# A change to a kernel

A Trainium2 kernel in raw Bass. Each change is traced through the code before it is run; then its result is given, and at the end why.

## The inputs

From the reference program:

~~~python
D_MODEL = 1024
BATCH = 1
SEQ = 512
DEPTH = 1
MIX_WIDTH = D_MODEL
ATTN_WIDTH = D_MODEL // 2
GDN_WIDTH = MIX_WIDTH - ATTN_WIDTH
DIFF_HEAD_DIM = 128
DIFF_QK_DIM = DIFF_HEAD_DIM // 2
DIFF_HEADS = ATTN_WIDTH // DIFF_HEAD_DIM
ATTN_BLOCK = 128
GDN_HEAD_DIM = 128
GDN_HEADS = GDN_WIDTH // GDN_HEAD_DIM
CONV_WIDTH = 4
GDN_CHUNK = 64
IN_COLS = 3 * ATTN_WIDTH + 4 * GDN_WIDTH + 2 * GDN_HEADS
N_KEYS = 128
N_EXPERTS = N_KEYS * N_KEYS
PEER_HEADS = 8
PEER_TOPK = 16
PEER_KEY_DIM = 256
PEER_HALF = PEER_KEY_DIM // 2
PEER_BLOCK = 128
MOD_CHUNKS = 6
NORM_EPS = 1e-6
NEG_INF = -1e30
kernel_name = "hymba_diffattn_gdn_peer_layer"
_drawn_inputs = setup_inputs
def setup_inputs(seed: int = 0) -> dict:
    key = jax.random.key(seed)
    ks = jax.random.split(key, 24)
    D = D_MODEL
    def nrm(k, shape, scale):
        return jax.random.normal(k, shape, jnp.float32) * scale
    dt = jnp.exp(jax.random.uniform(ks[10], (DEPTH, GDN_HEADS), jnp.float32,
                                    minval=math.log(1e-3), maxval=math.log(1e-1)))
    return {
        "x": nrm(ks[0], (BATCH, SEQ, D), 1.0),
        "c": nrm(ks[1], (BATCH, D), 1.0),
        "w_mod": nrm(ks[2], (DEPTH, D, MOD_CHUNKS * D), 0.5 * D ** -0.5),
        "b_mod": nrm(ks[3], (DEPTH, MOD_CHUNKS * D), 0.01),
        "pre_mix_gain": 1.0 + nrm(ks[4], (DEPTH, D), 0.02),
        "post_mix_gain": 1.0 + nrm(ks[5], (DEPTH, D), 0.02),
        "pre_ffn_gain": 1.0 + nrm(ks[6], (DEPTH, D), 0.02),
        "post_ffn_gain": 1.0 + nrm(ks[7], (DEPTH, D), 0.02),
        "w_in": nrm(ks[8], (DEPTH, D, IN_COLS), D ** -0.5),
        "conv_w": nrm(ks[9], (DEPTH, CONV_WIDTH, 3 * GDN_WIDTH), CONV_WIDTH ** -0.5),
        "a_log": jnp.log(jax.random.uniform(ks[11], (DEPTH, GDN_HEADS), jnp.float32,
                                             minval=1.0, maxval=16.0)),
        "dt_bias": dt + jnp.log(-jnp.expm1(-dt)),
        "lambda_q1": nrm(ks[12], (DEPTH, DIFF_QK_DIM), 0.1),
        "lambda_k1": nrm(ks[13], (DEPTH, DIFF_QK_DIM), 0.1),
        "lambda_q2": nrm(ks[14], (DEPTH, DIFF_QK_DIM), 0.1),
        "lambda_k2": nrm(ks[15], (DEPTH, DIFF_QK_DIM), 0.1),
        "attn_norm_gain": 1.0 + nrm(ks[16], (DEPTH, DIFF_HEAD_DIM), 0.02),
        "gdn_norm_gain": 1.0 + nrm(ks[17], (DEPTH, GDN_HEAD_DIM), 0.02),
        "w_out": nrm(ks[18], (DEPTH, MIX_WIDTH, D), MIX_WIDTH ** -0.5),
        "w_query": nrm(ks[19], (DEPTH, D, PEER_HEADS * PEER_KEY_DIM), D ** -0.5),
        "sub_keys": nrm(ks[20], (DEPTH, PEER_HEADS, 2, N_KEYS, PEER_HALF), PEER_HALF ** -0.5),
        "expert_down": nrm(ks[21], (DEPTH, N_EXPERTS, D), D ** -0.5),
        "expert_up": nrm(ks[22], (DEPTH, N_EXPERTS, D), D ** -0.5),
    }
def setup_inputs(seed=0):
    import zlib
    import numpy as np
    out = dict(_drawn_inputs(seed))
    spreads = {}
    factors = {'post_ffn_gain': 8.0, 'lambda_q2': 4.591, 'gdn_norm_gain': 3.018}
    for name, (base, spread) in spreads.items():
        noise = np.random.default_rng([zlib.crc32(name.encode()), seed]).standard_normal(out[name].shape)
        drawn = base * np.exp(spread * noise) if base else spread * noise
        out[name] = __import__('jax').numpy.asarray(drawn.astype(out[name].dtype))
    for name, factor in factors.items():
        out[name] = (out[name] * factor).astype(out[name].dtype)
    return out
~~~

## The kernel

This version passes the check below. Parts that the changes do not touch are left out, as marked.

~~~python
import math
from contextlib import ExitStack
import concourse.bass as bass
from concourse import mybir
F32 = mybir.dt.float32
F32R = mybir.dt.float32r
BF16 = mybir.dt.bfloat16
I32 = mybir.dt.int32
U32 = mybir.dt.uint32
ALU = mybir.AluOpType
ACT = mybir.ActivationFunctionType
AX_X = mybir.AxisListType.X
P = 128
D = 1024
SEQ = 512
KD = D // P
NB = SEQ // P
H = 4
HD = 128
QK = 64
CH = 64
NCH = SEQ // CH
EPS = 1e-6
# ... lines 24 to 29 left out
T_VA, T_Z, T_KQ, T_GDN, T_OUT, T_QUERY = 0, 4, 8, 16, 28, 36
SLOT0 = T_KQ + 2
# ... lines 32 to 35 left out
RAW = 4
SPLIT = 2
AHEAD = RAW + 2
WSLOT = 4
BEST = [9 + 24 * b for b in range(NB)]
NG = NB - 1
TD = NG * P
ROWS = 8
PICKS = PH * TOPK
APICK = 8
MGROUP = 32
DOWN_BANK = (6, 7, 4, 5)
GATE_TILE = 116
# ... lines 49 to 54 stand in the diff
    return (3 * half + r % 2, r // 2) if r < 16 else (3 * half + 2, r - 16)
def build(nc, x, c, mod_tiles, mod_bias_col, gain_cols, in_tiles,
          ba_w, conv_col, a_log, dt_bias, lambdas, head_gain_cols, out_tiles, query_tiles, keys_t,
          expert_tiles, out):
    act_dram = nc.dram_tensor("act_scratch", (N_TILES, P, SEQ), F32).ap()
    gate_flat = nc.dram_tensor("gate_scratch", (CELLS + NG * P * PICKS,), F32).ap()
    gate_dram = gate_flat[0:CELLS].rearrange("(n p t) -> n p t", n=N_TILES, p=P)
    x1_dram = nc.dram_tensor("x1_scratch", (NB, P, D), F32).ap()
    with ExitStack() as ctx:
        def sem(name):
            return ctx.enter_context(nc.semaphore(name))
# ... lines 66 to 74 left out
        ident = at("ident", [P, P], F32)
        acol = at("acol", [P, 2, KD], F32)
        bcol = at("bcol", [P, 2, KD], F32)
# ... lines 78 to 83 left out
        gate_m = at("gate_m", [P, D], F32)
        gate_f = at("gate_f", [P, D], F32)
        raw = at("raw", [P, RAW, D], F32)
        whi = at("whi", [P, SPLIT, D], F32R)
        wlo = at("wlo", [P, SPLIT, D], F32R)
        acts = cursor[0]
        act_hi = at("act_hi", [P, KD, SEQ], F32R)
        act_lo = at("act_lo", [P, KD, SEQ], F32R)
        phase = cursor[0]
        xn = at("xn", [P, NB, D], F32)
        kbeg = at("kbeg", [P, NB, 512], F32, phase)
        kdec = at("kdec", [P, NB, 512], F32)
        modx = at("modx", [P, 4, D], F32, phase)
        l2r = at("l2r", [P, 8, SEQ], F32, phase)
        modr = at("modr", [P, 8, D], F32)
        cursor[0] -= 4 * D * 4
        onat = at("onat", [P, NB, D], F32, cursor[0] - 4 * D * 4)
        xs2 = at("xs2", [P, NB, D], F32, cursor[0] - 4 * D * 4)
# ... lines 102 to 104 left out
        osq = at("osq", [P, NB * D], F32, kq)
# ... lines 106 to 109 left out
        qkvT = at("qkvT", [P, 12, SEQ], F32)
# ... lines 111 to 116 left out
        bias = at("bias", [P, 2, 512], F32, t_base)
# ... lines 118 to 121 left out
        wk = at("wk", [P, 4, 512], F32, t_base + 2 * 512 * 4)
        vbeta = at("vbeta", [P, NB, 512], F32, after_t)
        c_row = at("c_row", [P, D], F32, after_t + D * 4)
# ... lines 125 to 154 left out
        eps_t = small[:, 0:1]
        ssq = small[:, 4:8]
        rstd = small[:, 8:12]
        ssq2 = small[:, 32:40]
        asm = small[:, 40:52].rearrange("p (s v) -> p s v", s=2)
        rx = small[:, 56:60]
# ... lines 161 to 175 left out
        bank = [ctx.enter_context(nc.psum_tensor(f"bank{i}", [P, 512], F32)) for i in range(8)]
# ... lines 177 to 181 left out
        modz = [at(f"modz{i}", [P, D], F32, base + 4096 * (i % 2))
                for i, base in enumerate(b for b in (va_at, k_at, t_base, t_base + 4 * SEQ * 4 * 2)
                                         for _ in range(2))]
        modf = at("modf", [P, 8, D], F32, phase + 32 * 1024)
        zeros = at("zeros", [P, NB * SEQ], F32, kq)
        cursor[0] = phase + 64 * 1024
        whi4 = at("whi4", [P, WSLOT, D], F32R)
        wlo4 = at("wlo4", [P, WSLOT, D], F32R)
# ... lines 190 to 210 left out
        a_in = at("a_in", [P, RAW, TD], F32)
        g_in = at("g_in", [P, RAW, TD], F32)
# ... lines 213 to 220 left out
        rows = at("rows", [P, ROWS, D], F32, phase + 32 * 1024)
        x1 = at("x1", [P, NB, D], F32, late)
        yo = at("yo", [P, NB, D], F32)
        ysp = at("ysp", [P, D], F32)
        csp = at("csp", [P, P], F32)
        tokcol = small[:, 60:64]
        s_raw = [sem(f"raw_landed{i}") for i in range(RAW)]
        s_hi = sem("split_hi_ready")
        s_lo = sem("split_lo_ready")
        s_used = sem("split_used")
        s_x = sem("x_landed")
# ... lines 232 to 235 left out
        s_modl += [sem(f"mod_then_gates_landed{i}") for i in range(4)]
        s_modu = sem("mod_used")
        s_pool = sem("pool_consts")
        s_xij = sem("masks_made")
        s_cc = sem("c_silu")
        s_cols = sem("mod_columns_read")
        s_ssq = sem("sum_of_squares")
        s_msq = sem("mean_square")
# ... lines 244 to 249 stand in the diff
        s_hfo = sem("odd_h_float")
        s_hhi = sem("h_hi")
        s_hlo = sem("h_lo")
        s_conv = sem("conv_done")
        s_silu = sem("silu_done")
        s_kq = sem("attn_kq_copied")
        s_nat = sem("natural_tiles_copied")
        s_ba = sem("ba_done")
# ... lines 258 to 362 left out
        def raw_wait(eng, n):
            eng.wait_ge(s_raw[n % RAW], 16 * (n // RAW + 1))
        block = ctx.enter_context(nc.Block())
        @block.sync
        def _(sp):
            dq = sp.dma_start
            dq(c_row[:], c.partition_broadcast(P)).then_inc(s_crow, 16)
            for b in range(NB):
                dq(xn[:, b, :], x[b]).then_inc(s_x, 16)
            for dst, src in [(gaincol[:], gain_cols), (modbcol[:], mod_bias_col), (baw[:], ba_w)]:
                dq(dst, src).then_inc(s_c, 16)
            def load_mod(m):
                if m == 16:
                    sp.wait_ge(s_xT, KD)
                if 8 <= m < 16:
                    sp.wait_ge(s_modu, m - 7)
                if 20 <= m < 24:
                    sp.wait_ge(s_modu, m - 3)
                if m == 24:
                    sp.wait_ge(s_av, H * NB)
                if 26 <= m < 40:
                    sp.wait_ge(s_uw, NB)
                if 32 <= m < 40:
                    sp.wait_ge(s_modu, m - 7)
                dst, landed, _ = mod_slot(m)
                dq(dst, mod_tiles[m]).then_inc(landed, 16)
            def load_raw(n, src):
                if n >= RAW:
                    sp.wait_ge(s_lo, n - RAW + 1)
# ... lines 392 to 409 stand in the diff
            sp.wait_ge(s_zm, 1)
            for q in range(TD * P // (NB * SEQ)):
                dq(gate_cells[:, q * NB * SEQ:(q + 1) * NB * SEQ], zeros[:]).then_inc(s_zst, 16)
            for m in range(24, 32):
                load_mod(m)
            for n in range(4, 8):
                load_raw(T_OUT + n, out_tiles[n])
                for m in range(2 * n + 24, 2 * n + 26):
                    load_mod(m)
            sp.wait_ge(s_on, NB)
            for b in range(NB):
                dq(xn[:, b, :], x[b]).then_inc(s_xr, 16)
            for n in range(4):
                load_raw(T_QUERY + n, query_tiles[n])
            for b in range(NB):
                sp.wait_ge(s_x1[b], 1)
                dq(x1_dram[b], xn[:, b, :]).then_inc(s_x1o, 16)
            sp.wait_ge(s_hlo, 2 * KD)
            sp.wait_ge(s_x1o, 16 * NB)
            dq(keys[:], keys_t).then_inc(s_key, 16)
            for n in range(4, 16):
                load_raw(T_QUERY + n, query_tiles[n])
            for n in range(AHEAD):
                load_raw(T_DOWN + n, expert_tiles[n])
            def down_tiles(t0, count):
                with sp.Fori(0, count // 4) as i:
                    for j in range(4):
# ... lines 437 to 439 left out
                        sp.wait_ge(s_lo, t + (T_DOWN + AHEAD - RAW + 1))
                        slot = (T_DOWN + AHEAD + j) % RAW
                        dq(raw[:, slot, :], expert_tiles[t + AHEAD]).then_inc(s_raw[slot], 16)
# ... lines 443 to 446 left out
            for m in range(40, N_MOD):
                load_mod(m)
# ... lines 449 to 454 left out
            for r in range(RAW):
# ... lines 456 to 459 left out
            def up_tile(t, j, raw_more, gates_more):
                slot = (T_UP + AHEAD + j) % RAW
                if raw_more:
                    sp.wait_ge(s_lo, t + (T_UP + AHEAD - RAW + 1))
                    dq(raw[:, slot, :], expert_tiles[t + (N_TILES + AHEAD)]).then_inc(s_raw[slot], 16)
                if gates_more:
                    sp.wait_ge(s_cf, t + RAW)
                    gates_in(t + 2 * RAW - 1, (j + RAW - 1) % RAW)
            for r in range(RAW - 1):
                sp.wait_ge(s_cf, r + 1)
                gates_in(r + RAW, r)
# ... lines 471 to 475 left out
            for t in range(N_TILES - 8, N_TILES):
                up_tile(t, t % 4, t + AHEAD < N_TILES, t + 2 * RAW - 1 < N_TILES)
# ... lines 478 to 482 left out
        def _(pool):
            g = nc.gpsimd
            g.memset(ident[:], 0.0)
            g.memset(ones[:], 1.0)
            g.memset(small[:, 0:1], EPS)
# ... lines 488 to 498 left out
            g.affine_select(out=ident[:], in_=ident[:], compare_op=ALU.not_equal, fill=1.0, base=0,
                            pattern=[[-1, P]], channel_multiplier=1).then_inc(s_pool, 1)
            def lo(n, j):
                pool.wait_ge(s_hi, n + 1)
                g.tensor_tensor(wlo[:, j % SPLIT, :], raw[:, j % RAW, :],
                                whi[:, j % SPLIT, :].bitcast(F32), ALU.subtract).then_inc(s_lo, 1)
            def lows(t0, t1):
                with pool.Fori(0, (t1 - t0) // RAW) as i:
                    for j in range(RAW):
# ... lines 508 to 514 stand in the diff
            for t in range(NB):
                q = qkvT[:, 0:H, t * P:(t + 1) * P]
                last = g.tensor_tensor(q, q, by_head(egT[:, t, :]), ALU.mult)
            last.then_inc(s_qg, 1)
            pool.wait_ge(s_uw, NB)
            for c in range(NCH - 1):
                pool.wait_ge(s_st, c + 1)
                g.tensor_tensor(by_head(carried), by_head(state[:]),
                                g_last[:, 4 * c:4 * c + 4].unsqueeze(2).to_broadcast([P, H, P]),
# ... lines 524 to 531 left out
            lows(T_OUT, T_QUERY)
            pool.wait_ge(s_xr, 16 * NB)
            for b in (0, 2):
                pool.wait_ge(s_yg, b // 2 + 1)
                g.tensor_tensor(xn[:, b, :], xn[:, b, :], xs2[:, b, :], ALU.add).then_inc(s_x1[b], 1)
            lows(T_QUERY, T_DOWN)
            for n in range(T_DOWN, T_DOWN + 2):
                pool.wait_ge(s_hi, n + 1)
                g.tensor_tensor(wlo4[:, n % WSLOT, :], raw[:, n % RAW, :],
                                whi4[:, n % WSLOT, :].bitcast(F32), ALU.subtract).then_inc(s_lo, 1)
# ... lines 542 to 585 left out
        def _(act):
            sc = nc.scalar
            def hi(n):
                raw_wait(act, n)
                if n >= T_DOWN:
                    sc.copy(whi4[:, n % WSLOT, :], raw[:, n % RAW, :]).then_inc(s_hi, 1)
                    return
                if n >= SPLIT:
                    act.wait_ge(s_used, n - SPLIT + 1)
# ... lines 595 to 642 stand in the diff
            def kq_copy(n):
                act.wait_ge(s_used, n + 1)
                h = (n - T_KQ) // 2
                dst, scale = (qaT, QK ** -0.5) if (n - T_KQ) % 2 else (kaT, 1.0)
                sc.mul(dst[:, h, :], bank[n % 2][:], scale).then_inc(s_kq, 1)
            hi(T_KQ + 2)
            kq_copy(T_KQ)
            hi(T_KQ + 3)
            kq_copy(T_KQ + 1)
# ... lines 652 to 654 left out
            sc.activation(g16(G_BETA), g16(G_BETA), ACT.Exp, scale=-1.0)
            sc.activation(g16(G_SP), g16(G_AY), ACT.Exp, scale=-1.0)
            sc.activation(alog4, alog4, ACT.Exp)
            sc.drain()
            sc.activation(g16(G_SP), g16(G_SP), ACT.Ln, bias=1.0).then_inc(s_lame, 1)
            def exps(i):
                act.wait_ge(s_mx, i + 1)
                n = (i % NB + 1) * P
                for m in range(2):
                    last = sc.activation(pr[:, i % 2, m, 0:n], pr[:, i % 2, m, 0:n], ACT.Exp,
                                         bias=asm[:, i % 2, 2 + m:3 + m],
                                         accum_out=asm[:, i % 2, 4 + m:5 + m])
                last.then_inc(s_ex, 1)
            def copy_t(i):
# ... lines 669 to 672 left out
                sc.copy(pT[:, i % 2, 0:n], bank[6][:, 0:n]).then_inc(s_ptc, 1)
            for s in range(T_OUT - SLOT0):
                hi(SLOT0 + s + 2)
# ... lines 676 to 681 left out
                if s in (10, 14):
                    g = (s - 10) // 4
                    act.wait_ge(s_conv, 4 * g + 4)
                    sc.activation(qkvT[:, 4 * g:4 * g + 4, :], qkvT[:, 4 * g:4 * g + 4, :],
# ... lines 686 to 689 left out
                    for n in range(4 * g, 4 * g + 4):
                        sc.activation(l2r[:, n, :], qkvT[:, n, :], ACT.Square).then_inc(s_sq, 1)
            for n in range(8):
                act.wait_ge(s_l2, n + 1)
                sc.activation(l2r[:, L2_ORDER[n], :], bank[SUM_BANK[n]][:], ACT.Ln,
                              bias=eps_t).then_inc(s_l2r, 1)
            def inverse_norm(n):
                act.wait_ge(s_l2r, n + 1)
                r = l2r[:, L2_ORDER[n], :]
                sc.activation(r, r, ACT.Exp, scale=-0.5).then_inc(s_l2e, 1)
            for n in range(4):
                inverse_norm(n)
            for t in range(NB):
                act.wait_ge(s_du[0], t + 1)
                sc.activation(LM[:, t, :], LM[:, t, :], ACT.Exp, scale=-1.0).then_inc(s_de, 1)
# ... lines 705 to 715 left out
            for t in range(NB):
                act.wait_ge(s_LT, t + 1)
                sc.copy(LT[:, t, :], bank[t][:]).then_inc(s_LTc, 1)
                act.wait_ge(s_t1, t + 1)
                sc.copy(TT[:, t, :], bank[4 + t][:]).then_inc(s_td, 1)
            act.wait_ge(s_conv, 12)
            def silu_v(h):
                last = sc.activation(qkvT[:, 8 + h, :], qkvT[:, 8 + h, :], ACT.Silu)
                if h == H - 1:
                    last.then_inc(s_silu, 1)
            for k in range(1, 6):
                for t in range(NB):
# ... lines 728 to 731 left out
                    sc.copy(PM[:, t, :], bank[t % 2][:]).then_inc(s_pc, 1)
                    if n in V_STEPS:
                        silu_v(V_STEPS.index(n))
                    if 2 <= n < 4 * NB + 2:
                        m = n - 2
                        act.wait_ge(s_tr, m + 1)
                        sc.copy(TT[:, m % NB, :], bank[4 + m % 2][:]).then_inc(s_tc, 1)
            for t in range(NB):
# ... lines 740 to 742 left out
                sc.copy(u[:, t, :], bank[2 * (t % 2)][:])
                sc.copy(wT[:, t, :], bank[2 * (t % 2) + 1][:]).then_inc(s_uwc, 1)
            def gate_copy(g):
                act.wait_ge(s_gsp, g + 1)
                for half in range(2):
                    last = sc.copy((gate_m, gate_f)[g][:, half * 512:(half + 1) * 512],
                                   bank[GATE_BANK[g] + half][:])
                last.then_inc(s_gate, 1)
            def head_squares(b, g0):
                for g in range(g0, g0 + H):
                    last = sc.activation(TT[:, b, (g % H) * HD:(g % H + 1) * HD],
                                         onat[:, b, g * HD:(g + 1) * HD], ACT.Square,
                                         accum_out=o_ms[:, 8 * b + g:8 * b + g + 1])
# ... lines 756 to 761 left out
            for c in range(NCH):
# ... lines 763 to 765 left out
                sc.copy(onat[r, t, 512:1024], bank[2 + c % 2][r, :]).then_inc(s_oc, 1)
# ... lines 767 to 769 left out
                if c == 1:
                    act.wait_ge(s_ams, 1)
                    sc.activation(heads(0), heads(0), ACT.Sqrt).then_inc(s_asq, 1)
                if c >= 2 and c % 2 == 0 or c == NCH - 1:
# ... lines 774 to 776 left out
                    sc.activation(rows, rows, ACT.Sqrt).then_inc(s_omr, 1)
            for k in range(KD):
                if k in (4, 6):
                    hi(T_OUT + k // 2)
                act.wait_ge(s_oT, k + 1)
                g = hgain[:, k // 4:k // 4 + 1]
                sc.activation(act_hi[:, k, :], bank[6 + k % 2][:], ACT.Identity, scale=g).then_inc(s_ohi, 1)
            def y_square(b, half):
                return sc.activation(osq[:, (2 * b + half) * 512:(2 * b + half + 1) * 512],
                                     bank[4 * half + b][:], ACT.Square,
                                     accum_out=ssq2[:, 2 * b + half:2 * b + half + 1])
            for n in range(T_OUT + 4, T_OUT + 6):
                hi(n)
            for b in range(NB):
                y_square(b, 0)
            for n in range(T_OUT + 6, T_QUERY):
                hi(n)
            for b in range(NB + 1):
                if b < NB:
                    if b < NB - 1:
                        act.wait_ge(s_yb, b + 1)
                    else:
                        act.wait_ge(s_used, T_QUERY)
                    y_square(b, 1).then_inc(s_yq, 1)
                if b >= 1:
                    act.wait_ge(s_ym, b)
                    sc.activation(rstd[:, b - 1:b], rstd[:, b - 1:b], ACT.Sqrt).then_inc(s_yr, 1)
            def x1_square(b):
                act.wait_ge(s_x1[b], 1)
# ... lines 806 to 812 stand in the diff
                act.wait_ge(s_rx, b // 2 + 1)
                sc.mul(xs2[:, b, :], xn[:, b, :], rx[:, b:b + 1]).then_inc(s_xs, 1)
            x1_square(0)
            x1_square(1)
            hi(T_QUERY)
            x1_square(2)
            x1_sqrt(0)
            x1_square(3)
            x1_sqrt(1)
            x1_scale(2)
            hi(T_QUERY + 1)
            shifted(1, hfl2)
            for n in range(16):
                act.wait_ge(s_used, T_QUERY + n + 1)
                if n >= 2:
                    act.wait_ge(s_qs, n - 1)
                sc.copy(qTs[:, n % 2, :], bank[n % 4][:]).then_inc(s_qT, 1)
                hi(T_QUERY + n + 2)
            def hi_of_down(i, j, t0):
                n = T_DOWN + 3 + t0 + j
                act.wait_ge(s_raw[n % RAW], i * 16 + 16 * (n // RAW + 1))
                sc.copy(whi4[:, n % WSLOT, :], raw[:, n % RAW, :]).then_inc(s_hi, 1)
            def gelu_of(i, j, t0, guarded=True):
                act.wait_ge(s_used, i * 4 + (T_DOWN + t0 + j + 1))
# ... lines 837 to 848 left out
            hi(T_DOWN + 2)
# ... lines 850 to 860 left out
            def round_coef(t, j):
                act.wait_ge(s_cf, t + 1)
                sc.copy(chi[:, j % WSLOT, :], coef[:, j % WSLOT, :]).then_inc(s_chi, 1)
# ... lines 864 to 868 left out
            def up_ahead(t, i, j, more):
                if more:
                    act.wait_ge(s_used, t + T_UP)
                    round_coef(t + 3, j + 3)
                    n = T_UP + 3 + j
                    act.wait_ge(s_raw[n % RAW], i * 16 + 16 * (n // RAW + 1))
                    sc.copy(whi4[:, n % WSLOT, :], raw[:, n % RAW, :]).then_inc(s_hi, 1)
# ... lines 876 to 879 left out
            def out_square(b):
                for half in range(2):
                    w = slice(half * 512, (half + 1) * 512)
                    last = sc.activation(yo[:, b, w], ysp[:, w] if b == NG else bank[2 * b + half][:],
                                         ACT.Square, accum_out=ssq2[:, 2 * b + half:2 * b + half + 1])
                return last
            for n in range(NB + 1):
                if n < NB:
# ... lines 888 to 890 left out
                    elif b < NG - 1:
                        act.wait_ge(s_yb, NB - 1 + b + 1)
                    else:
                        act.wait_ge(s_used, T_ALL)
                    out_square(b).then_inc(s_yq, 1)
                if n >= 1:
                    b = FINISH[n - 1]
                    act.wait_ge(s_ym, NB + n)
                    sc.activation(rstd[:, b:b + 1], rstd[:, b:b + 1], ACT.Sqrt).then_inc(s_yr, 1)
        @block.tensor
        def _(pe):
            mm = nc.tensor.matmul
            def split_wait(n):
                pe.wait_ge(s_lo, n + 1)
            def column_tile(slot, out_bank, h_low=None, whi=whi, wlo=wlo):
                for k in range(KD):
                    if h_low is not None:
                        pe.wait_ge(s_hlo, h_low + k + 1)
                    w = slice(k * P, (k + 1) * P)
                    mm(out_bank[:], whi[:, slot, w], act_hi[:, k, :], start=(k == 0), stop=False)
                    mm(out_bank[:], whi[:, slot, w], act_lo[:, k, :], start=False, stop=False)
                    last = mm(out_bank[:], wlo[:, slot, w], act_hi[:, k, :], start=False,
                              stop=(k == KD - 1))
                last.then_inc(s_used, 1)
            def natural_tile(slot, q, banks, block_done=None):
                for b in range(NB):
                    for kk in range(2):
                        k = 2 * q + kk
                        w = slice(kk * 512, (kk + 1) * 512)
                        a = slice(b * P, (b + 1) * P)
                        mm(banks[b][:], act_hi[:, k, a], whi[:, slot, w], start=(k == 0), stop=False)
                        mm(banks[b][:], act_hi[:, k, a], wlo[:, slot, w], start=False, stop=False)
                        last = mm(banks[b][:], act_lo[:, k, a], whi[:, slot, w], start=False,
                                  stop=(k == KD - 1))
                    if block_done is not None and b < NB - 1:
# ... lines 926 to 949 stand in the diff
                mm(bank[2][0:8, :], baw_hi[:, k, :], act_hi[:, k, :], start=(k == 0), stop=False)
                mm(bank[2][0:8, :], baw_hi[:, k, :], act_lo[:, k, :], start=False, stop=False)
                last = mm(bank[2][0:8, :], baw_lo[:, k, :], act_hi[:, k, :], start=False,
                          stop=(k == KD - 1))
            last.then_inc(s_baT, 1)
            for n in range(T_KQ, SLOT0):
                split_wait(n)
                column_tile(n % SPLIT, bank[n % 2])
            pe.wait_ge(s_bac, 1)
            for b in range(NB):
                last = nc.tensor.transpose(bank[3][:, b * 8:b * 8 + 8], baT[:, b * P:(b + 1) * P],
                                           ident[0:8, 0:8])
            last.then_inc(s_ba, 1)
            def scores(i):
# ... lines 964 to 972 left out
                for m in range(2):
                    r = slice(m * QK, (m + 1) * QK)
                    last = mm(bank[2 + 2 * (i % 2) + m][:, 0:(b + 1) * P], qaT[r, h, b * P:(b + 1) * P],
                              kaT[r, h, 0:(b + 1) * P], start=True, stop=True)
                last.then_inc(s_sc, 1)
            def transposes(i):
# ... lines 979 to 981 left out
                for j in range(i % NB + 1):
                    last = nc.tensor.transpose(bank[6][:, j * P:(j + 1) * P],
                                               pr[:, i % 2, 0, j * P:(j + 1) * P], ident[:])
                last.then_inc(s_pt, 1)
            def values(i):
# ... lines 987 to 990 left out
                for j in range(b + 1):
                    last = mm(bank[7][:, 0:HD], pT[:, i % 2, j * P:(j + 1) * P],
                              va[:, j, h * HD:(h + 1) * HD], start=(j == 0), stop=(j == b))
                last.then_inc(s_av, 1)
            def norm_sums(n):
# ... lines 996 to 999 left out
                elif n == 4:
# ... lines 1001 to 1003 left out
                mm(bank[SUM_BANK[n]][:], ones[:], l2r[:, L2_ORDER[n], :], start=True,
                   stop=True).then_inc(s_l2, 1)
            for s in range(T_OUT - SLOT0):
                n = SLOT0 + s
                split_wait(n)
                if n - 2 < T_GDN:
                    pe.wait_ge(s_kq, n - 2 - T_KQ + 1)
                else:
                    pe.wait_ge(s_conv, n - 2 - T_GDN + 1)
                column_tile(n % SPLIT, bank[n % 2])
# ... lines 1014 to 1029 left out
            mm(bank[7][:, 0:16], masks[:, M_U, :], g16(G_LOG), start=True, stop=True).then_inc(s_gc, 1)
            for t in range(NB):
                if t == 0:
                    pe.wait_ge(s_conv, 11)
                elif t < 3:
# ... lines 1035 to 1191 left out
            def out_tile(n):
                split_wait(n)
                pe.wait_ge(s_olo, KD if n >= T_OUT + 4 else 2 * (n - T_OUT) + 2)
# ... lines 1195 to 1206 left out
            for k in range(KD):
                if k >= 4:
                    if k % 2:
                        pe.wait_ge(s_hfo, k // 2 - 1)
                    else:
                        pe.wait_ge(s_hf, KD + k // 2 - 1)
                for b in range(NB):
                    last = nc.tensor.transpose(bank[4 + k % 4][:, blk(b)], xs2[:, b, blk(k)], ident[:])
                last.then_inc(s_xT, 1)
# ... lines 1216 to 1233 left out
            def down_tile(i, j, free):
                t = i * 4 + j
                pe.wait_ge(s_lo, t + (T_DOWN + 1))
# ... lines 1237 to 1252 left out
            def up_tile(t, j, start, stop):
                pe.wait_ge(s_lo, t + (T_UP + 1))
                pe.wait_ge(s_clo, t + 1)
                for b in range(NG):
# ... lines 1257 to 1259 left out
                    for half in range(2):
                        w = slice(half * 512, (half + 1) * 512)
                        o = bank[2 * b + half][:]
                        mm(o, chi[:, j % WSLOT, a], whi4[:, j % WSLOT, w], start=start, stop=False,
                           skip_group_check=True)
                        mm(o, chi[:, j % WSLOT, a], wlo4[:, j % WSLOT, w], start=False, stop=False,
                           skip_group_check=True)
                        last = mm(o, clo[:, j % WSLOT, a], whi4[:, j % WSLOT, w], start=False, stop=stop,
# ... lines 1268 to 1270 left out
                last.then_inc(s_used, 1)
# ... lines 1272 to 1279 left out
        def _(dve):
            v = nc.vector
            tt, ts, stt = v.tensor_tensor, v.tensor_scalar, v.scalar_tensor_tensor
            def bc(ap16, t):
                return ap16[:, 4 * t:4 * t + 4].unsqueeze(2).to_broadcast([P, H, P])
            dve.wait_ge(s_pool, 1)
            lt = wk[:, 0, P:2 * P]
            same = wk[:, 0, 2 * P:3 * P]
            xo = wk[:, 1, 0:P].bitcast(I32)
            xk = wk[:, 2:4, :].rearrange("p a n -> p (a n)").bitcast(I32)
# ... lines 1290 to 1293 left out
            ts(same, xo, CH, None, ALU.is_lt)
# ... lines 1295 to 1298 left out
            tt(masks[:, M_U, :], masks[:, M_U, :], ident[:], ALU.add)
            for k in range(6):
                ts(xk[:, k * P:(k + 1) * P], xo, k, None, ALU.logical_shift_right)
            v.drain()
            ts(masks[:, M_FIRST, :], xk[:, 0:P], 1, None, ALU.is_equal)
            ts(masks[:, MT:MT + 6, :], xk[:, 0:6 * P].rearrange("p (k n) -> p k n", k=6), 1, None,
# ... lines 1305 to 1309 left out
            ts(masks[:, M_NOT_STRICT, :], masks[:, M_STRICT, :], -1.0, NEG, ALU.add, ALU.mult)
            v.drain()
            ts(masks[:, M_NOT_U, :], masks[:, M_U, :], -1.0, -NEG, ALU.add, ALU.mult)
            ts(negm[:], rel[:], 0.0, NEG, ALU.is_lt, ALU.mult).then_inc(s_xij, 1)
            def mod_tile(m):
# ... lines 1315 to 1319 left out
                v.tensor_tensor_reduce(out=t, in0=t, in1=gate_f[:], scale=1.0, scalar=0.0, op0=ALU.mult,
                                       op1=ALU.add, accum_out=modcol[:, part, k:k + 1]).then_inc(s_modu, 1)
            def mod_columns(half, k0, k1):
                v.drain()
                w = slice(k0, k1)
                tt(bcol[:, half, w], modcol[:, 3 * half, w], modbcol[:, 3 * half, w], ALU.add)
                tt(acol[:, half, w], modcol[:, 3 * half + 1, w], modbcol[:, 3 * half + 1, w], ALU.add)
                v.drain()
                stt(out=acol[:, half, w], in0=acol[:, half, w], scalar=1.0, in1=gaincol[:, half, w],
                    op0=ALU.add, op1=ALU.mult).then_inc(s_cols, 1)
            def gate_columns(g):
                v.drain()
                tt(gcol[:, g, :], modcol[:, 3 * g + 2, :], modbcol[:, 3 * g + 2, :], ALU.add)
                v.drain()
                tt(gcol[:, g, :], gcol[:, g, :], gaincol[:, 2 + g, :], ALU.mult).then_inc(s_gcol, 1)
            def low(half, k, buf):
# ... lines 1336 to 1357 stand in the diff
                mod_tile(m)
            gate_columns(0)
            def conv(n):
                dve.wait_ge(s_used, T_GDN + n + 1)
                o = qkvT[:, n, :]
                ps = bank[n % 2]
                ts(o, ps[:], conv_w[:, n, 3:4], None, ALU.mult)
                for j in (2, 1, 0):
# ... lines 1366 to 1376 left out
            ts(hgain[:, 0:1], hgain[:, 0:1], 1.0 - LAMBDA_INIT, None, ALU.mult)
# ... lines 1378 to 1380 left out
            tt(lam[:, 2:3], lam[:, 0:1], lam[:, 1:2], ALU.subtract)
            v.drain()
            ts(lam[:, 2:3], lam[:, 2:3], LAMBDA_INIT, -1.0, ALU.add, ALU.mult)
# ... lines 1384 to 1393 left out
            ts(g16(G_BETA), g16(G_BETA), 1.0, None, ALU.add)
# ... lines 1395 to 1399 left out
            def biased(i):
                h, b = divmod(i, NB)
                n = (b + 1) * P
                if b == 0:
                    stt(out=bias[:, h % 2, :], in0=rel[:], scalar=-(2.0 ** (-8.0 * (h + 1) / H)),
# ... lines 1405 to 1409 left out
                for m in range(2):
                    v.tensor_tensor_reduce(out=pr[:, i % 2, m, 0:n], in0=bank[2 + 2 * (i % 2) + m][:, 0:n],
                                           in1=bias[:, h % 2, 512 - n:512], scale=1.0, scalar=-3e38,
                                           op0=ALU.add, op1=ALU.max, accum_out=asm[:, i % 2, m:m + 1])
                v.drain()
                ts(asm[:, i % 2, 2:4], asm[:, i % 2, 0:2], -1.0, None, ALU.mult).then_inc(s_mx, 1)
            def difference(i):
# ... lines 1417 to 1422 left out
                ts(pr[:, i % 2, 0, 0:n], pr[:, i % 2, 0, 0:n], a[:, 0:1], None, ALU.mult)
# ... lines 1424 to 1434 left out
            for s in range(T_OUT - SLOT0):
# ... lines 1436 to 1439 left out
                if SLOT0 + s == T_OUT - 1:
                    dve.wait_ge(s_used, T_OUT)
                    decay_spread()
                    attn_out(s - 2)
                if T_GDN <= SLOT0 + s < T_OUT:
# ... lines 1445 to 1472 left out
            def first_level(t):
# ... lines 1474 to 1484 left out
                tt(by_head(Tm[:, t, :]), ident[:].unsqueeze(1).to_broadcast([P, H, P]),
                   by_head(Tm[:, t, :]), ALU.subtract).then_inc(s_t0, 1)
# ... lines 1487 to 1515 left out
            def updated(n):
                k, t = divmod(n, NB)
                dve.wait_ge(s_tt, n + 1)
                if k < 4:
                    tt(Tm[:, t, :], Tm[:, t, :], bank[2 + t % 2][:], ALU.subtract).then_inc(s_tm, 1)
                else:
                    tt(TT[:, t, :], TT[:, t, :], bank[4 + t % 2][:], ALU.subtract).then_inc(s_td, 1)
# ... lines 1523 to 1531 left out
            def mean_squares(t):
                dve.wait_ge(s_osq, t + 1)
                rows = o_ms[:, 8 * t + 4:8 * t + 8]
                ts(rows, rows, 1.0 / HD, EPS, ALU.mult, ALU.add).then_inc(s_oms, 1)
# ... lines 1536 to 1550 left out
            for c in range(NCH):
# ... lines 1552 to 1554 left out
                tt(vnew[r, :], u[r, t, :], bank[0][r, :], ALU.subtract).then_inc(s_vn, 1)
                if c == 1:
                    dve.wait_ge(s_asq, 1)
                    ts(heads(0), heads(0), 1.0 / HD, EPS, ALU.mult, ALU.add).then_inc(s_ams, 1)
# ... lines 1559 to 1576 left out
            for k in range(KD):
                dve.wait_ge(s_ohi, k + 1)
                stt(out=act_lo[:, k, :], in0=bank[6 + k % 2][:], scalar=hgain[:, k // 4:k // 4 + 1],
                    in1=act_hi[:, k, :].bitcast(F32), op0=ALU.mult, op1=ALU.subtract).then_inc(s_olo, 1)
            for m in range(30, 40):
                mod_tile(m)
            mod_columns(1, 0, KD)
            def block_mean(b):
                dve.wait_ge(s_yq, b + 1)
                tt(rstd[:, b:b + 1], ssq2[:, 2 * b:2 * b + 1], ssq2[:, 2 * b + 1:2 * b + 2], ALU.add)
                v.drain()
                ts(rstd[:, b:b + 1], rstd[:, b:b + 1], 1.0 / D, EPS, ALU.mult, ALU.add).then_inc(s_ym, 1)
            def block_root(b):
                dve.wait_ge(s_yr, b + 1)
                v.reciprocal(rstd[:, b:b + 1], rstd[:, b:b + 1])
                v.drain()
            def y_gated(b):
                for half in range(2):
                    w = slice(half * 512, (half + 1) * 512)
                    last = stt(out=xs2[:, b, w], in0=bank[4 * half + b][:], scalar=rstd[:, b:b + 1],
                               in1=gate_m[:, w], op0=ALU.mult, op1=ALU.mult)
                if b % 2 == 0:
                    last.then_inc(s_yg, 1)
            def x1_added(b):
                v.drain()
                tt(xn[:, b, :], xn[:, b, :], xs2[:, b, :], ALU.add).then_inc(s_x1[b], 1)
            def x1_mean(pair):
                dve.wait_ge(s_ssq, NB + 2 + 2 * pair)
                w = slice(2 * pair, 2 * pair + 2)
                ts(rx[:, w], ssq[:, w], 1.0 / D, EPS, ALU.mult, ALU.add).then_inc(s_msq, 1)
            def x1_root(pair):
                dve.wait_ge(s_rt, 2 + pair)
                w = slice(2 * pair, 2 * pair + 2)
                v.reciprocal(rx[:, w], rx[:, w]).then_inc(s_rx, 1)
            def x1_scaled(b):
                ts(xs2[:, b, :], xn[:, b, :], rx[:, b:b + 1], None, ALU.mult).then_inc(s_xs1, 1)
            def y_mean(b):
                block_mean(b)
            def y_root(b):
# ... lines 1616 to 1639 left out
            for k in range(0, KD, 2):
                dve.wait_ge(s_xT, KD + k + 2)
                if k >= 4:
                    v.drain()
                ts(hfl2[:, (k + 1) % 4, :], bank[4 + (k + 1) % 4][:], acol[:, 1, k + 1:k + 2], bcol[:, 1, k + 1:k + 2],
                   ALU.mult, ALU.add).then_inc(s_hfo, 1)
                low(1, k, hfl2)
                low(1, k + 1, hfl2)
# ... lines 1648 to 1653 left out
            def splits(count):
                for _ in range(count):
                    n = split[0]
                    dve.wait_ge(s_hi, n + 1)
                    tt(wlo4[:, n % WSLOT, :], raw[:, n % RAW, :], whi4[:, n % WSLOT, :].bitcast(F32),
                       ALU.subtract).then_inc(s_lo, 1)
                    split[0] += 1
            def top16(lists, between):
                half = len(lists) // 2
                def maxima(part, w):
                    for vals, _, src in part:
# ... lines 1665 to 1668 left out
                def struck(part):
                    for vals, _, src in part:
# ... lines 1671 to 1693 left out
            def sparse_picks():
                ts(idx_row[:], esp[:], float(N_TILES * P), None, ALU.add)
                ts(idx_act[:], esp[:], float(SEQ), tokcol[:, NG:NB], ALU.mult, ALU.add)
# ... lines 1697 to 1722 left out
            def retrieve(b):
# ... lines 1724 to 1739 left out
                tt(best[:], best[:], gsum[:, 0:PH].unsqueeze(2).to_broadcast([P, PH, TOPK]),
                   ALU.subtract).then_inc(s_best, 1)
# ... lines 1742 to 1778 left out
            dve.wait_ge(s_lo, T_DOWN + 2)
# ... lines 1780 to 1783 left out
            def coef_of(t):
                j = t % RAW
                dve.wait_ge(s_ain[j], AIN0 + 16 * (t // RAW + 1))
                dve.wait_ge(s_gin[j], GIN0 + 16 * (t // RAW + 1))
                tt(coef[:, t % WSLOT, :], a_in[:, j, :], g_in[:, j, :], ALU.mult).then_inc(s_cf, 1)
            def clo_of(t):
                dve.wait_ge(s_chi, t + 1)
                tt(clo[:, t % WSLOT, :], coef[:, t % WSLOT, :], chi[:, t % WSLOT, :].bitcast(F32),
                   ALU.subtract).then_inc(s_clo, 1)
            def add_row(k):
# ... lines 1794 to 1801 left out
                if k == 0:
                    ts(ysp[:], rows[:, 0, :], c, None, ALU.mult).then_inc(s_axpy, 1)
# ... lines 1804 to 1825 left out
            def out_mean(n):
# ... lines 1827 to 1830 left out
                ts(rstd[:, b:b + 1], rstd[:, b:b + 1], 1.0 / D, EPS, ALU.mult, ALU.add).then_inc(s_ym, 1)
# ... lines 1832 to 1885 left out
        "in_tiles": np.concatenate([natural_tiles(va), natural_tiles(z),
                                    np.stack([column_tiles(ka), column_tiles(qa)], 1).reshape(8, P, D),
                                    column_tiles(qkv)]),
# ... lines 1889 to 1909 left out
~~~

## The check

Each version is built for the chip and then run in the instruction-level simulator with its race detector on. The run must end, and the outputs must be finite and agree with the reference within bounds. A version can fail by a data race, a semaphore race, a deadlock, NaN or inf, wrong values, a read of memory that it has not written, or a refusal by the build. The simulator fills memory that was never written with NaN and refuses most reads of bytes that still belong to an earlier tile.

## Change 1, to the kernel above

~~~diff
--- before.py
+++ after.py
@@ -49,6 +49,7 @@
 GATE_BANK = (6, 0)
 CELLS = N_TILES * P * TD
 SGROUP = 8
+WARM = 10
 FINISH = (3, 0, 1, 2)
 def mod_order(m):
     half, r = divmod(m, 24)
@@ -244,6 +245,8 @@
         s_rt = sem("root")
         s_rst = sem("inverse_root")
         s_xs = sem("x_scaled")
+        s_xsd = sem("x_squared_then_scaled_by_vector")
+        s_xcp = sem("x_transposed_copied")
         s_xs1 = sem("x1_scaled")
         s_xT = sem("x_transposed")
         s_hf = sem("h_float")
@@ -392,18 +395,19 @@
                 dq(raw[:, n % RAW, :], src).then_inc(s_raw[n % RAW], 16)
             for m in range(16):
                 load_mod(m)
-                if m in (7, 9, 11, 13):
-                    load_raw((m - 7) // 2, in_tiles[(m - 7) // 2])
+                if m % 4 == 3:
+                    for n in (m // 2 - 1, m // 2):
+                        load_raw(n, in_tiles[4 * (n % 2) + n // 2])
             for dst, src in [(mrow[:, 0:48], conv_col),
                              (hgain, head_gain_cols),
                              (alog4, a_log.partition_broadcast(P)),
                              (dt4, dt_bias.partition_broadcast(P)),
                              (lam_in, lambdas.partition_broadcast(P))]:
                 dq(dst, src).then_inc(s_hc, 16)
-            for n in range(4, T_OUT):
+            for n in range(T_KQ, T_OUT):
+                for m in range(2 * n, min(2 * n + 2, 24)):
+                    load_mod(m)
                 load_raw(n, in_tiles[n])
-                for m in range(2 * n + 8, min(2 * n + 10, 24)):
-                    load_mod(m)
             for n in range(4):
                 load_raw(T_OUT + n, out_tiles[n])
             gate_cells = gate_flat[0:CELLS].rearrange("(p q) -> p q", p=P)
@@ -508,7 +512,8 @@
                         lo(i * RAW + (t0 + j), t0 + j)
             def by_head(ap):
                 return ap.rearrange("p (h n) -> p h n", h=H)
-            lows(0, T_OUT)
+            pool.wait_ge(s_lo, T_KQ)
+            lows(T_KQ, T_OUT)
             pool.wait_ge(s_sc, H * NB)
             g.memset(zeros[:], 0.0).then_inc(s_zm, 1)
             pool.wait_ge(s_kg, 2 * NB)
@@ -595,48 +600,75 @@
                 sc.copy(whi[:, n % SPLIT, :], raw[:, n % RAW, :]).then_inc(s_hi, 1)
             act.wait_ge(s_crow, 16)
             sc.activation(gate_f[:], c_row[:], ACT.Silu).then_inc(s_cc, 1)
+            act.wait_ge(s_pool, 1)
+            sc.activation(rx[:, 0:1], eps_t, ACT.Sqrt)
             act.wait_ge(s_x, 16 * NB)
-            for b in range(NB):
+            for b in range(2):
                 sc.activation(qkvT[:, 0:2, :], xn[:, b, :].rearrange("p (a n) -> p a n", a=2),
                               ACT.Square, accum_out=ssq[:, b:b + 1]).then_inc(s_ssq, 1)
                 act.wait_ge(s_ssq, b + 1)
-            act.wait_ge(s_msq, 1)
-            sc.activation(rstd, rstd, ACT.Sqrt).then_inc(s_rt, 1)
+            act.wait_ge(s_xsd, 2)
+            sc.activation(rstd, ssq, ACT.Sqrt, scale=1.0 / D, bias=eps_t).then_inc(s_rt, 1)
             act.wait_ge(s_rst, 1)
-            for b in range(NB):
+            for b in range(2):
                 last = sc.mul(xn[:, b, :], xn[:, b, :], rstd[:, b:b + 1])
             last.then_inc(s_xs, 1)
+            def x_copied(k):
+                act.wait_ge(s_xT, k + 1)
+                sc.copy(qkvT[:, k, :], bank[k][:]).then_inc(s_xcp, 1)
+            def h_made(k):
+                act.wait_ge(s_cols, k // 2 + 1)
+                if k >= 4:
+                    act.wait_ge(s_hlo, k - 3)
+                if k < 2:
+                    act.wait_ge(s_xT, k + 1)
+                else:
+                    act.wait_ge(s_xcp, k - 1)
+                sc.activation(wk[:, k % 4, :], bank[k][:] if k < 2 else qkvT[:, k, :], ACT.Identity,
+                              bias=bcol[:, 0, k:k + 1], scale=acol[:, 0, k:k + 1]).then_inc(s_hf, 1)
+                act.wait_ge(s_hf, k + 1)
+                sc.copy(act_hi[:, k, :], wk[:, k % 4, :]).then_inc(s_hhi, 1)
+            hi(0)
+            x_copied(2)
+            x_copied(3)
             act.wait_ge(s_c, 16 * 3)
+            act.wait_ge(s_xij, 1)
+            h_made(0)
+            h_made(1)
+            hi(1)
+            for k in range(4, KD):
+                x_copied(k)
             sc.copy(baw_hi[:], baw[:]).then_inc(s_bas, 1)
-            act.wait_ge(s_xij, 1)
+            hi(2)
+            h_made(2)
+            h_made(3)
+            hi(3)
+            for q in range(2, 4):
+                h_made(2 * q)
+                h_made(2 * q + 1)
+                hi(2 * q)
+                hi(2 * q + 1)
             def shifted(half, buf):
                 for k in range(KD + 1):
-                    if k < KD and (half == 0 or k % 2 == 0):
+                    if k < KD and k % 2 == 0:
                         act.wait_ge(s_xT, KD * half + k + 1)
-                        act.wait_ge(s_cols, k // 2 + 1 if half == 0 else 5)
+                        act.wait_ge(s_cols, 5)
                         if k >= 4:
                             act.wait_ge(s_hlo, KD * half + k - 3)
-                        sc.activation(buf[:, k % 4, :], bank[4 + k % 4 if half else 6 + k % 2][:], ACT.Identity,
+                        sc.activation(buf[:, k % 4, :], bank[4 + k % 4][:], ACT.Identity,
                                       bias=bcol[:, half, k:k + 1],
                                       scale=acol[:, half, k:k + 1]).then_inc(s_hf, 1)
                     if k >= 1:
-                        if half == 0:
-                            act.wait_ge(s_hf, k)
-                        elif k % 2:
+                        if k % 2:
                             act.wait_ge(s_hf, KD + k // 2 + 1)
                         else:
                             act.wait_ge(s_hfo, k // 2)
                         sc.copy(act_hi[:, k - 1, :], buf[:, (k - 1) % 4, :]).then_inc(s_hhi, 1)
-                    if half == 0 and k in (1, 3, 5, 7):
-                        hi((k - 1) // 2)
-            shifted(0, wk)
-            for n in range(T_Z - 2, T_Z):
-                hi(n + 2)
-            act.wait_ge(s_used, T_Z)
+            hi(T_KQ)
+            act.wait_ge(s_used, T_KQ - 1)
             for b in range(NB):
                 sc.copy(va[:, b, :], bank[b][:]).then_inc(s_nat, 1)
-            for n in range(T_Z, T_KQ):
-                hi(n + 2)
+            hi(T_KQ + 1)
             act.wait_ge(s_used, T_KQ)
             for b in range(NB):
                 sc.activation(zs[:, b, :], bank[4 + b][:], ACT.Silu).then_inc(s_nat, 1)
@@ -806,7 +838,7 @@
                 sc.activation(osq[:, b * D:(b + 1) * D], xn[:, b, :], ACT.Square,
                               accum_out=ssq[:, b:b + 1]).then_inc(s_ssq, 1)
             def x1_sqrt(pair):
-                act.wait_ge(s_msq, 2 + pair)
+                act.wait_ge(s_msq, 1 + pair)
                 r = rx[:, 2 * pair:2 * pair + 2]
                 sc.activation(r, r, ACT.Sqrt).then_inc(s_rt, 1)
             def x1_scale(b):
@@ -926,24 +958,22 @@
                         last.then_inc(block_done, 1)
                 last.then_inc(s_used, 1)
             pe.wait_ge(s_pool, 1)
+            pe.wait_ge(s_ssq, 1)
+            for _ in range(WARM):
+                mm(bank[0][:, 0:P], ident[:], ident[:], start=True, stop=True)
             pe.wait_ge(s_xs, 1)
-            def x_transposes(k):
-                if k >= 2:
-                    pe.wait_ge(s_hf, k - 1)
+            pe.wait_ge(s_xsd, 3)
+            for k in range(KD):
                 for b in range(NB):
-                    last = nc.tensor.transpose(bank[6 + k % 2][:, b * P:(b + 1) * P],
+                    last = nc.tensor.transpose(bank[k][:, b * P:(b + 1) * P],
                                                xn[:, b, k * P:(k + 1) * P], ident[:])
                 last.then_inc(s_xT, 1)
-            for k in range(4):
-                x_transposes(k)
-            for n in range(T_VA, T_KQ):
+            for n in range(T_KQ):
                 split_wait(n)
-                if n < T_Z:
-                    pe.wait_ge(s_hlo, 2 * n + 2)
-                natural_tile(n % SPLIT, n % 4, bank[0:4] if n < T_Z else bank[4:8])
+                pe.wait_ge(s_hlo, n // 2 * 2 + 2)
                 if n < 2:
-                    x_transposes(2 * n + 4)
-                    x_transposes(2 * n + 5)
+                    pe.wait_ge(s_xcp, (2, 6)[n])
+                natural_tile(n % SPLIT, n // 2, bank[4:8] if n % 2 else bank[0:4])
             pe.wait_ge(s_nat, NB)
             pe.wait_ge(s_bas, 2)
             for k in range(KD):
@@ -1336,22 +1366,36 @@
                 dve.wait_ge(s_hhi, KD * half + k + 1)
                 tt(act_lo[:, k, :], buf[:, k % 4, :], act_hi[:, k, :].bitcast(F32),
                    ALU.subtract).then_inc(s_hlo, 1)
+            def weight_low(n):
+                dve.wait_ge(s_hi, n + 1)
+                tt(wlo[:, n % SPLIT, :], raw[:, n % RAW, :], whi[:, n % SPLIT, :].bitcast(F32),
+                   ALU.subtract).then_inc(s_lo, 1)
+            dve.wait_ge(s_x, 16 * NB)
+            for b in range(2, NB):
+                v.tensor_tensor_reduce(out=qkvT[:, 2 * b:2 * b + 2, :].rearrange("p a n -> p (a n)"),
+                                       in0=xn[:, b, :], in1=xn[:, b, :], scale=1.0, scalar=0.0, op0=ALU.mult,
+                                       op1=ALU.add, accum_out=ssq[:, b:b + 1]).then_inc(s_xsd, 1)
             dve.wait_ge(s_c, 16 * 3)
-            for r in range(4):
-                for m in range(4 * r, 4 * r + 4):
+            for q in range(4):
+                for m in range(4 * q, 4 * q + 4):
                     mod_tile(m)
-                    if m == 1:
-                        dve.wait_ge(s_ssq, NB)
-                        ts(rstd, ssq, 1.0 / D, EPS, ALU.mult, ALU.add).then_inc(s_msq, 1)
-                    if m == 2:
+                    if m == 0:
                         dve.wait_ge(s_rt, 1)
                         v.reciprocal(rstd, rstd).then_inc(s_rst, 1)
-                mod_columns(0, 2 * r, 2 * r + 2)
-                if r >= 1:
-                    low(0, 2 * r - 2, wk)
-                    low(0, 2 * r - 1, wk)
-            low(0, KD - 2, wk)
-            low(0, KD - 1, wk)
+                        v.drain()
+                        for b in range(2, NB):
+                            last = ts(xn[:, b, :], xn[:, b, :], rstd[:, b:b + 1], None, ALU.mult)
+                        last.then_inc(s_xsd, 1)
+                    if q >= 1 and m == 4 * q + 1:
+                        weight_low(2 * q - 1)
+                mod_columns(0, 2 * q, 2 * q + 2)
+                if q == 0:
+                    weight_low(0)
+                low(0, 2 * q, wk)
+                low(0, 2 * q + 1, wk)
+                if q >= 1:
+                    weight_low(2 * q)
+            weight_low(T_KQ - 1)
             dve.wait_ge(s_bas, 1)
             tt(baw_lo[:], baw[:], baw_hi[:].bitcast(F32), ALU.subtract).then_inc(s_bas, 1)
             for m in range(16, 24):
~~~

### Trace

1. Hunks in order.
- WARM = 10.
- New semaphores s_xsd and s_xcp.
- SP: raw tiles 0..7 load in pairs after mods 3, 7, 11, 15, alternating va and z. Tiles 8..27 load with mods 16..23 ahead of raw.
- Pool: waits s_lo >= 8, then `lows(T_KQ, T_OUT)`.
- ACT: Sqrt into rx[:,0:1]. Squares for b = 0, 1 only. Sqrt straight from ssq. Transposed x copied to qkvT[2..7]; h_made into wk and act_hi; hi(0..9) moved; `shifted` reduced to half 1.
- ACT: x1_sqrt waits s_msq >= 1 + pair.
- PE: 10 warm matmuls in bank 0, transposes k into bank k, natural tiles alternate banks 0..3 and 4..7.
- DVE: squares for b = 2, 3, scaling of those blocks, weight_low(0..7), interleaved low().

2. Tile order. Tile n loads `in_tiles[4 * (n % 2) + n // 2]`: n=0 is va 0, n=1 is z 0 (index 4), n=6 is va 3, n=7 is z 3. PE uses q = n // 2 and banks 0..3 for even n, 4..7 for odd. The start at k = 0 falls in tiles 0 and 1, the stop at k = 7 in 6 and 7. The wait `n // 2 * 2 + 2` gives hlo 2, 2, 4, 4, 6, 6, 8, 8, which covers k = 2q+1.

3. Can tile 0 overwrite a bank still holding transposed x? Banks 0 and 1 are read by h_made(0), (1), then hhi, then hlo 2. Banks 2 and 3 are covered by `s_xcp` >= 2, as copies run 2, 3, 4..7. Tile 1 waits s_xcp >= 6, so banks 4..7 are free.
The va copies wait s_used >= 7 (tile 6 done) and the z copies wait 8, while `pe.wait_ge(s_nat, NB)` still precedes bank 2 and column tiles in banks 0 and 1.

4. qkvT. ACT squares write slots 0, 1; DVE squares write 4..7. ACT waits s_xsd >= 2 before x_copied. h_made(k) waits s_xcp >= k-1, exactly the count after copy k. conv overwrites the slots only after s_used >= 17, behind hlo 8. All accesses ordered.

5. Norm start. ssq[2:4] come with s_xsd 2, ssq[0:2] with the ACT waits on s_ssq 1 and 2. `ACT.Sqrt, scale=1.0 / D, bias=eps_t` equals the old formula; eps_t is behind s_pool. DVE reciprocates after s_rt 1, drains, scales blocks 2, 3, and raises s_xsd to 3. PE waits s_xs 1 and s_xsd 3. The ACT scaling waits s_rst. The operands are SBUF fp32 with [P,1] scalars, legal. The warm matmuls and the bank 0 transpose are both on PE, in issue order.

6. Could the early interleave lock up?
- DVE: mods 0..3, cols 1, weight_low(0) needs hi(0); low(0), low(1) need h_made(0), (1). ACT reaches these with s_cols 1.
- weight_low(1) at m=5 needs hi(1), issued after h_made(1).
- hi(2) waits s_used 1: tile 0 has lo 1, hlo 2, xcp 2.
- hi(3) waits s_used 2: tile 1 has lo 2, xcp 6.
- Middle: hi(4), hi(5) wait tiles 2, 3, having lo 3, 4 and hlo 4. weight_low(3) at m=9 needs hi(3), already possible.
- Last: hi(7) waits s_used 6; tile 5 has lo 6 from m=13. hi(8) and hi(9) wait 7 and 8, tiles 6 and 7 with hlo 8, lo 7 and 8.

7. SP. raw 4, 5 wait s_lo 1, 2 after mod 11; weight_low(1) needs only mods through 5. raw 6, 7 wait 3, 4, and weight_low(3) needs mod 9. mod 12..15 wait s_modu 5..8. mod 16 waits s_xT 8, protecting xn. mods 20..23 wait 17..20, from mods 16..19, already issued. No cycle here.

8. wlo and wk. weight_low(2) rewrites wlo slot 0 after s_hi 3, whose hi(2) waited s_used 1. Pool takes over only at s_lo >= 8, so two engines never race to raise s_lo. wk reuse at k >= 4 waits s_hlo k-3, and the mask scratch there is protected by `act.wait_ge(s_xij, 1)`. That closes it.

9. Later users of the renumbered semaphores. s_msq lost its one early increment, and x1_sqrt was lowered from 2 + pair to 1 + pair. s_rt still has one early increment, so x1_root's 2 + pair holds. s_cols 4 then 5 holds; s_hf, s_hhi, s_hlo each stand at 8 after half 0.

10. Is s_ssq renumbered too? Before, `for b in range(NB)` raised it to 4; now `for b in range(2)` raises it to 2, and the DVE squares raise s_xsd instead. The later user is x1_mean, which no hunk touches: `dve.wait_ge(s_ssq, NB + 2 + 2 * pair)`, so 6 for pair 0 and 8 for pair 1. x1_square adds one per block, four in all, so the printed total is 2 + 4 = 6.

11. By hand on ACT: x1_square(0) gives 3, (1) gives 4, hi(T_QUERY), x1_square(2) gives 5, then x1_sqrt(0) waits `s_msq` >= 1. Only x1_mean(0) raises s_msq to 1, and it needs s_ssq >= 6. The sixth increment is x1_square(3), which sits behind x1_sqrt(0) on ACT. ACT waits for DVE and DVE for ACT. Even past that, x1_mean(1) needs 8 against a total of 6.

12. Could an unseen line add increments? The old counts match exactly: 4 + 2 = 6 after squares 0 and 1, 4 + 4 = 8 after all. No unseen extra increment is needed for the old thresholds, and the diff adds none. The DVE calls of x1_mean are in omitted lines, but s_msq has no other printed source and the old protocol needed them.

13. Weighing: the rebuilt early phase shows ordered accesses, correct tile pairing and no cycle. The certain fault is the stale threshold on s_ssq, met on every schedule at the x1 normalisation, before any output is stored. The forecast is a deadlock between ACT at x1_sqrt(0) and DVE at x1_mean(0).

Verdict before the run: it deadlocks (chance of passing: 3 in 100).

### Result

The version deadlocked.

~~~text
DeadlockException: Deadlock detected!
simulate(): machine quiescent with 13 timeline(s) still parked — deadlock:
  Core 0: DVE waits for ACT, ACT waits for DVE.
  The program has branches, so an instruction said to be still to come may never run.
  Core 0: DVE is stuck at I-8217 (TensorScalarPtr, kernel.py:1650): sum_of_squares (Sem124) is 5 and must be >= 6. ACT I-3609 (Activation, kernel.py:838) would add 1, but comes 1 instruction after I-3607, where ACT is stuck.
  Core 0: ACT is stuck at I-3607 (Activation, kernel.py:843): mean_square (Sem125) is 0 and must be >= 1. DVE I-8217 (TensorScalarPtr, kernel.py:1650) would add 1, but DVE is stuck at it; 1 more instruction would add to it.
  Core 0: PL is stuck at I-861 (TensorTensor, kernel.py:507): split_hi_ready (Sem104) is 37 and must be >= 38. ACT I-3616 (TensorCopy, kernel.py:600) wo
~~~

## Trying a fix

Steps 10 and 11 found this fault. `sum_of_squares` is s_ssq, at 5 after x1_square(2) where x1_mean(0) needs 6; `mean_square` is s_msq, at 0 where x1_sqrt(0) needs 1. The base `NB` in x1_mean must become 2, which gives 4 and 6.

~~~diff
--- before.py
+++ after.py
@@ -1646,5 +1646,5 @@
                 tt(xn[:, b, :], xn[:, b, :], xs2[:, b, :], ALU.add).then_inc(s_x1[b], 1)
             def x1_mean(pair):
-                dve.wait_ge(s_ssq, NB + 2 + 2 * pair)
+                dve.wait_ge(s_ssq, 4 + 2 * pair)
                 w = slice(2 * pair, 2 * pair + 2)
                 ts(rx[:, w], ssq[:, w], 1.0 / D, EPS, ALU.mult, ALU.add).then_inc(s_msq, 1)
~~~

The early phase raises s_ssq twice, so 4 and 6 stand for x1_square(1) and x1_square(3), the same events as before. x1_mean(0) can then raise s_msq to 1 and x1_sqrt(0) passes. The simulator reached this point without a race report, so the early phase looks sound. The remaining risk is another stale count after the x1 normalisation, or a left-out line that waits on s_ssq, s_msq or s_rt. Chance of passing: 88 in 100.

The patched version passed the check.

The run confirms that the new threshold ends the deadlock and that nothing later fails the check; the patched version was not run on a chip. The patch cures the fault: 4 and 6 now stand for x1 squares 0 and 1, and for all four. It adds no order and gives up no part of the change. The one changed line was tested alone against the failing version, and the printed code shows no other wait on `s_ssq` left stale.

## Why change 1 failed

The deciding rule, that a wait cannot be met by an increment that is itself queued behind a wait depending on it, follows from the code and the message. Before the change the four early increments made the old threshold mean that x1 squares 0 and 1 were done. The Trainium skill's page on debugging hangs lists unsatisfiable semaphore waits as a cause, so a chip would hang too; not run.

The trace in hindsight. Steps 10 and 11 decided it, and they hold. The remark in step 11 that pair 1 would need 8 against a total of 6 is sound arithmetic, but the run stops earlier; the repair lowers that threshold to 6 as well. The calls of `x1_mean` lie in left-out lines, and the message confirms that DVE reaches the wait. The pass of the patched version supports steps 2 to 9 in the simulator only.

To carry over. When a change adds or drops increments of a running-count semaphore, or moves some to another semaphore or engine, recompute every later threshold on that semaphore, including waits in functions the diff does not touch, and compare each with the increments issued before the producer itself blocks.
